# A change to a kernel

A Trainium2 kernel in raw Bass. Each change is traced through the code before it is run; then its result is given, and at the end why.

## The inputs

From the reference program:

~~~python
D_MODEL = 1024
BATCH = 1
SEQ = 1024
DEPTH = 2
DEC_BATCH = 8
DEC_SEQ = 16
PAST_LEN = 256
CHUNK = 64
QBLOCK = 128
N_GROUPS = 4
GROUP_W = D_MODEL // N_GROUPS
MIX_W = N_GROUPS * GROUP_W
EPS = 1e-6
MLA_H = 4
MLA_DN = 64
MLA_DR = 32
MLA_DV = GROUP_W // MLA_H
MLA_R = 128
ROPE_THETA = 10000.0
DIFF_H = 4
DIFF_DH = GROUP_W // (2 * DIFF_H)
SGU_H = 4
SGU_CHUNK = 128
SGU_DC = GROUP_W // SGU_H
GDN_H = 4
GDN_DK = GROUP_W // GDN_H
GDN_DV = GROUP_W // GDN_H
GDN_CONV = 4
GDN_CHUNK = 64
D_FF = 2816
FFN_CONV = 3
T5_BUCKETS = 32
T5_MAX_DIST = 128
IN_COLS = (MLA_H * (MLA_DN + MLA_DR), MLA_R, MLA_DR,
           2 * DIFF_H * DIFF_DH, 2 * DIFF_H * DIFF_DH, 2 * DIFF_H * DIFF_DH,
           GROUP_W, GROUP_W,
           3 * GROUP_W, GROUP_W, GDN_H, GDN_H)
D_IN = sum(IN_COLS)
kernel_name = 'hybrid_streaming_encoder_step'
~~~

The reference program's inputs, by name, type and shape:

~~~text
x_prompt: float32 [1, 1024, 1024]
x_sample: float32 [8, 16, 1024]
cache_mla_latent: float32 [2, 8, 256, 128]
cache_mla_krope: float32 [2, 8, 256, 32]
cache_diff_k: float32 [2, 8, 256, 4, 2, 32]
cache_diff_v: float32 [2, 8, 256, 4, 64]
state_gdn_conv: float32 [2, 8, 3, 768]
state_gdn_s: float32 [2, 8, 4, 64, 64]
state_ffn_conv: float32 [2, 8, 2, 5632]
t5_table: float32 [32, 4]
final_g: float32 [1024]
norm1_g: float32 [2, 1024]
w_in: float32 [2, 1024, 2856]
mla_lat_g: float32 [2, 128]
mla_w_uk: float32 [2, 128, 4, 64]
mla_w_uv: float32 [2, 128, 4, 64]
diff_lam_q1: float32 [2, 32]
diff_lam_k1: float32 [2, 32]
diff_lam_q2: float32 [2, 32]
diff_lam_k2: float32 [2, 32]
diff_sub_g: float32 [2, 64]
sgu_ln_g: float32 [2, 256]
sgu_ln_b: float32 [2, 256]
sgu_w: float32 [2, 4, 128, 128]
sgu_b: float32 [2, 4, 128]
gdn_conv_w: float32 [2, 4, 768]
gdn_a_log: float32 [2, 4]
gdn_dt_bias: float32 [2, 4]
gdn_norm_g: float32 [2, 64]
w_out: float32 [2, 1024, 1024]
norm2_g: float32 [2, 1024]
ffn_w_up: float32 [2, 1024, 5632]
ffn_conv_w: float32 [2, 3, 5632]
ffn_w_down: float32 [2, 2816, 1024]
~~~

## The kernel

This version passes the check below. Parts that the changes do not touch are left out, as marked.

~~~python
from contextlib import ExitStack, contextmanager
import concourse.bass as bass
from concourse import mybir
F32 = mybir.dt.float32
F32R = mybir.dt.float32r
ALU = mybir.AluOpType
ACT = mybir.ActivationFunctionType
AX_X = mybir.AxisListType.X
P = 128
DEPTH = 2
D_MODEL, SEQ, DEC_BATCH, DEC_SEQ, PAST = 1024, 1024, 8, 16, 256
SAMPLE = DEC_BATCH * DEC_SEQ
TOK = SEQ + SAMPLE
KD = D_MODEL // P
TT = TOK // P
PT_TILES = SEQ // P
NB, BLK = 3, TOK // 3
HEADS, HD = 4, 64
# ... lines 19 to 67 left out
    tiles, ups = [], 0
# ... lines 69 to 78 left out
def build(nc, d):
    top = ExitStack()
    with top:
# ... lines 82 to 85 left out
        def at(name, shape, byte, dtype=F32):
            used[name] = used.get(name, 0) + 1
            size = 4
            for n in shape[1:]:
                size *= n
            byte = int(byte)
            assert byte % 32 == 0 and byte + size <= 4 * slab, (name, byte, size)
            return nc.alloc_sbuf_tensor_at(name if used[name] == 1 else f"{name}_{used[name]}", shape, dtype,
                                           offset=base + byte)
        def R(rows, more=0):
            return 49152 + int(rows * ROW) // 32 * 32 + more
# ... lines 97 to 146 left out
        PS = top.enter_context(nc.psum_tensor("PS", [P, 8, 512], F32))
        keep_names = ("w_in0", "w_in1", "w_hi", "w_lo", "x_moved", "kept_out", "out_done", "y_moved", "split_kept0", "split_kept1", "states_out")
        lsem = [top.enter_context(nc.semaphore(n)) for n in keep_names]
        w_loaded, (w_hid, w_lod, x_moved, kept_out, out_done, y_moved, kept0, kept1, states_out) = lsem[0:2], lsem[2:]
        def C(name):
            return cst[:, CC[name][0]:CC[name][1]]
# ... lines 153 to 157 left out
        def K8(name, rows, a=0, b=None):
# ... lines 159 to 171 left out
        def stage(*names):
            with ExitStack() as st:
                sems = [st.enter_context(nc.semaphore(n)) for n in names]
# ... lines 175 to 252 left out
        def bank(n, b, r=P):
# ... lines 254 to 360 left out
        def mla_stage(l):
# ... lines 362 to 368 left out
            with stage("mla_aux", "prod_ready", "freed_a", "freed_v", "lat_sq_ready", "lat_sum", "lat_ready", "kr_ready",
# ... lines 370 to 419 left out
                def _(act):
# ... lines 421 to 432 left out
                    for n in (0, 1):
                        for b in range(NB):
                            act.wait_ge(ready, (QN + n) * NB + b + 1)
                            for e in range(2):
                                ins = act.mul(qT[0:64, 2 * n + e, b * BLK:(b + 1) * BLK],
# ... lines 438 to 446 left out
                def _(dve):
# ... lines 448 to 474 left out
                    for b in range(NB):
# ... lines 476 to 479 left out
                        for hh in range(HEADS):
                            ins = dve.tensor_tensor(qT[64:96, hh, b * BLK:(b + 1) * BLK],
# ... lines 482 to 502 left out
        def diff_stage(l, bias_p):
            halves = at("split_rows", [P, 2, 2, TOK], R(24), F32R)
# ... lines 505 to 508 left out
            with stage("prod_ready", "freed_a", "dv_ready", "dv_freed", "lam_link", "lam_exp", "lam_dot", "bias_in",
# ... lines 510 to 612 left out
                def _(dve):
# ... lines 614 to 646 left out
                    for n in range(DIFF_TILES):
# ... lines 648 to 650 left out
                        for b in range(NB):
# ... lines 652 to 655 left out
                            ins = dve.tensor_tensor(halves[:, n % 2, 1, cols], src[:, cols],
# ... lines 657 to 664 left out
        def expand_stage(kT, val, lat_s):
            with stage("wide_ready", "wide_freed", "turned") as (block, (wready, wfreed, tready)):
                @block.tensor
                def _(pe):
# ... lines 669 to 677 left out
                    pe.transpose(PS[:, 6, 0:P], latT[:, SM], C("ident")).then_inc(tready, 1)
# ... lines 679 to 706 left out
        def prompt_attention(block, sems, comps, q_of, k_of, v_of, Pb, PTb, stat, bias, o_out, minus_lam=None):
            s_ready, max_done, p_done, r_ready, p_scaled, w_ready, pt_ready, pt_done, av_done, o_done, lnk = sems
            units = [(i, hh) for i in range(PT_TILES) for hh in range(HEADS)]
            U = len(units)
            def S(v, c):
# ... lines 712 to 717 left out
            def _(pe):
# ... lines 719 to 737 left out
                def values(v):
                    i, hh = units[v]
                    pe.wait_ge(pt_done, v + 1)
                    if hh == 0 and i >= 2:
                        pe.wait_ge(o_done, i - 1)
# ... lines 743 to 755 left out
            def _(dve):
# ... lines 757 to 769 left out
                for v in range(U):
# ... lines 771 to 780 left out
                    if comps == 2:
                        dve.wait_ge(p_scaled, v + 1)
                        dve.scalar_tensor_tensor(out=Pb[:, v % 2, 0, 0:n], in0=Pb[:, v % 2, 1, 0:n],
                                                 scalar=stat[:, 2, v, 1:2], in1=Pb[:, v % 2, 0, 0:n],
                                                 op0=ALU.mult, op1=ALU.add).then_inc(w_ready, 1)
# ... lines 786 to 790 left out
            def _(act):
                def copy_turned(v):
# ... lines 793 to 796 left out
                    act.copy(PTb[:, v % 2, 0:P * (i + 1)], PTP[:, 0:P * (i + 1)]).then_inc(pt_done, 1)
                def copy_out(i):
                    act.wait_ge(av_done, HEADS * (i + 1))
                    act.copy(o_out[:, :, i * P:(i + 1) * P],
                             PS[:, 6 + i % 2, 0:256].rearrange("p (t q) -> p t q", t=2)).then_inc(o_done, 1)
                for v in range(U):
                    i, hh = units[v]
                    n = P * (i + 1)
                    for c in range(comps):
# ... lines 806 to 808 left out
                        act.activation(Pb[:, v % 2, c, 0:n], S(v, c)[:, 0:n], ACT.Exp, bias=stat[:, 0, v, c:c + 1],
# ... lines 810 to 818 left out
                copy_out(PT_TILES - 1)
        class GdnStart:
            SEMS = ("zeroed", "s0_in", "moved", "decay_ready")
            LAG = 3
            MASKS = ("ident", "tri64", "neg64", "tri16", "neg16")
# ... lines 824 to 838 stand in the diff
                sp.wait_ge(self.zeroed, 1)
                for r in range(2):
                    rows = slice(64 * r, 64 * r + 64)
                    sp.dma_start(self.Sb[rows, :, :, 64 * r:64 * r + 64], d["c_gs"][l, rows]).then_inc(self.s0_in, 16)
                sp.wait_ge(self.moved, 32)
                sp.wait_ge(self.s0_in, 32)
            def decays(self, pe):
                cols8 = PS[:, 3, 384:384 + 8 * TT].rearrange("p (t c) -> p t c", c=8)
                for lo, hi, tri, blk in ((0, PT_TILES, "tri64", "blk64"), (PT_TILES, TT, "tri16", "blk16")):
                    pe.matmul(cols8[:, lo:hi, 0:4], C(tri), gd[:, lo:hi, :], start=True, stop=True)
                    mm = pe.matmul(cols8[:, lo:hi, 4:8], C(blk), gd[:, lo:hi, :], start=True, stop=True)
                mm.then_inc(self.decay_ready, 1)
            def columns(self, dve, link):
                for e, name in enumerate(self.MASKS):
                    for c in range(2):
                        ch = slice(64 * c, 64 * c + 64)
                        dve.tensor_copy(self.near[ch, e, :], C(name)[ch, ch])
                dve.memset(self.vn[:, :], 0.0)
                dve.memset(self.S[:, :, :, :], 0.0)
# ... lines 858 to 860 left out
        def head_norm_stage(parts, div, eps, prepare=None, sums_of=None, load=None, start=None):
# ... lines 862 to 866 left out
            col = at("head_col", [P, TT, 8], R(28))
            eps_c = at("head_eps", [P, TT, 8], R(28, 288))
            with stage("sq_ready", "sum_ready", "back_ready", "norm_done", "head_link", "recip_done", "root_done",
# ... lines 870 to 897 left out
                def _(act):
# ... lines 899 to 907 left out
                    def root(b):
# ... lines 909 to 914 left out
                        act.copy(inv[0:rows, b, :], PS[0:rows, 3, 0:BLK]).then_inc(row_done, 1)
# ... lines 916 to 949 left out
                def _(dve):
# ... lines 951 to 969 left out
                    def apply(b):
                        for n, (src, scale, gate) in enumerate(parts):
                            u = b * tiles + n
                            dve.wait_ge(back_ready, u + 1)
                            ins = dve.scalar_tensor_tensor(out=part(src, b), in0=part(src, b), scalar=scale,
                                                           in1=PS[:, 4 + u % BACK, 0:BLK], op0=ALU.mult, op1=ALU.mult)
                            if gate is not None:
                                link(ins)
                                dve.wait_ge(silu_done, len(gates))
                                ins = dve.tensor_tensor(part(src, b), part(src, b), part(gate, b), ALU.mult)
                            ins.then_inc(norm_done, 1)
# ... lines 981 to 987 left out
        def diff_gdn_stage(l, bias):
            pad = GDN_TAPS - 1
            W, S0 = conv_rows(GDN_TAPS)
            L = W - pad
# ... lines 992 to 1008 left out
            def S(c):
# ... lines 1010 to 1028 left out
            with stage(*names) as (block, sems):
# ... lines 1030 to 1193 left out
                def _(dve):
                    def attention():
# ... lines 1196 to 1208 left out
                        for v in range(U):
# ... lines 1210 to 1215 left out
                            dve.scalar_tensor_tensor(out=Pb[:, v % 2, 0, 0:n], in0=Pb[:, v % 2, 1, 0:n],
                                                     scalar=stat[:, 2, v, 1:2], in1=Pb[:, v % 2, 0, 0:n],
                                                     op0=ALU.mult, op1=ALU.add).then_inc(w_ready, 1)
# ... lines 1219 to 1227 left out
                    def projection():
                        link = Link(dve, glnk)
                        for t in range(ITEMS):
                            n, j = divmod(t - 26, TILE_ITEMS)
                            if 0 <= n < 6 and j % 2 == 0 and j // 2 < GDN_TAPS:
# ... lines 1233 to 1241 left out
                                else:
                                    ins = dve.scalar_tensor_tensor(out=acc[:, 0:L], in0=r[:, j:j + L], scalar=w,
# ... lines 1244 to 1246 left out
                                    else:
                                        ins.then_inc(cdone, 1)
# ... lines 1249 to 1251 left out
                def _(act):
                    def attention():
# ... lines 1254 to 1260 left out
                        def copy_out(m):
                            pair, i = divmod(m, PT_TILES)
                            act.wait_ge(av_done, 2 * (m + 1))
                            act.copy(d_out[:, pair, i * P:(i + 1) * P], PS[:, 5, 0:P]).then_inc(o_done, 1)
# ... lines 1265 to 1283 left out
                    def projection():
                        for t in range(ITEMS):
# ... lines 1286 to 1289 left out
                            if j == 0 and 0 <= u < GDN_TILES * NB:
# ... lines 1291 to 1297 left out
                                if n >= 6:
                                    act.copy(r[:, b * BLK:(b + 1) * BLK], src).then_inc(fa, 1)
                                elif b < 2:
                                    act.copy(r[:, pad + b * BLK:pad + (b + 1) * BLK], src).then_inc(fa, 1)
                                else:
                                    rest = SEQ - 2 * BLK
                                    act.copy(r[:, pad + 2 * BLK:pad + SEQ], src[:, 0:rest])
                                    act.copy(sample_view(r, GDN_TAPS, pad, DEC_SEQ),
# ... lines 1306 to 1310 left out
        def gdn_mix_stage(l, begun):
            order = [0, 2, 1, 3]
            LAG = begun.LAG
            dc, vn, S, Sb, qd = begun.dc, begun.vn, begun.S, begun.Sb, begun.qd
            near = begun.near
            gb = at("g_wide", [P, HEADS, 64], R(22, 0))
            TF = at("T_last", [P, HEADS, 64], R(22, 1024))
            ec = at("exp_col", [P, TT, 8], R(22, 2336))
            LT = at("decay_gap", [P, HEADS, 64], R(22, 2624))
            LTn = at("decay_gap_strict", [P, HEADS, 64], R(22, 3648))
            Er = at("exp_row", [P, 2, P], R(22, 4672))
            kb = at("k_beta", [P, 256], R(22, 7168))
            kt = at("k_tail", [P, LAG, 256], R(22, 9792))
            kbT = at("k_betaT", [P, 2, P], R(22, 12864))
            N0 = at("N_first", [P, HEADS, 64], R(22, 13888))
# ... lines 1326 to 1332 stand in the diff
            ktm = at("k_tail_masked", [P, DEC_BATCH, 256], R(31.3, 8192))
            ws_rows = at("ws_rows", [P, 256], R(31.3, 16384))
            IDENT, TRI, NEG_ = 0, (3, 1), (4, 2)
# ... lines 1336 to 1347 stand in the diff
                halves = (slice(0, 64), slice(64, 128))
                def levels(k):
                    return 4 if k == 0 else 6
                def tile_of(k):
                    return PT_TILES if k == 0 else k - 1
                def levels_before(k, less):
                    return sum(levels(j) - less for j in range(k))
                def chunks_before(k):
                    return 0 if k == 0 else 2 * k - 1
                def states_before(k):
                    return 0 if k == 0 else ROUNDS + 2 * (k - 1)
                def flat(ap):
                    return ap.rearrange("p o i -> p (o i)")
                def powers(s):
                    return W[:, 1 + s % 2]
                def walk(prep, level, scan):
# ... lines 1364 to 1370 stand in the diff
                                level(k, s)
                            if k >= 1:
                                scan(k - 1, s)
                            if prep_step is not None and k + 1 < TT:
                                prep(k + 1, prep_step)
                @block.sync
                def _(sp):
                    sp.wait_ge(st_done, ROUNDS)
                    for r in range(2):
                        rows = slice(64 * r, 64 * r + 64)
                        sp.dma_start(d["o_gs_s"][l, rows], Sb[rows, :, :, 64 * r:64 * r + 64]).then_inc(states_out, 16)
# ... lines 1382 to 1391 stand in the diff
                    for k in range(TT):
                        pool.wait_ge(gap_exp, k + 1)
                        pool.tensor_tensor(LTn[:, :, :], LT[:, :, :], masked(NEG_[int(k >= 1)]),
                                           ALU.mult).then_inc(gap_masked, 1)
                        pool.wait_ge(gap_masked, 2 * k + 1)
                        pool.tensor_tensor(LT[:, :, :], LT[:, :, :], masked(TRI[int(k >= 1)]),
                                           ALU.mult).then_inc(gap_masked, 1)
                        if k == 1:
                            pool.wait_ge(kb_ready, 1)
                            for b in range(DEC_BATCH):
                                ins = pool.tensor_scalar(ktm[:, b, :], kt[:, 0, :], C("batch_of_row")[:, b:b + 1],
                                                         None, ALU.mult)
                            ins.then_inc(ktm_ready, 1)
                        pool.wait_ge(nt0_done, k + 1)
                        pool.wait_ge(power_done, levels_before(k, 0))
                        pool.tensor_tensor(powers(1)[:, :, 64:128], NT0[:, :, :], masked(IDENT),
                                           ALU.add).then_inc(t1_done, 1)
                @block.tensor
                def _(pe):
                    def prep(k, i):
                        t = tile_of(k)
                        cols = slice(t * P, (t + 1) * P)
                        if i == 0:
                            pe.wait_ge(g_wide_ready, k + 1)
                            if k >= 1:
                                pe.wait_ge(n0_done, k)
# ... lines 1418 to 1427 left out
                        elif i == 1:
                            if k >= 1:
                                pe.wait_ge(qk_done, k)
# ... lines 1431 to 1450 left out
                        else:
                            pe.wait_ge(nt0_done, k + 1)
                            pe.wait_ge(qk_done, k + 1)
# ... lines 1454 to 1458 left out
                    def level(k, s):
                        L = levels(k)
                        pe.wait_ge(power_done, levels_before(k, 0) + s)
                        if s == 0:
                            pe.wait_ge(nt0_done, k + 1)
                            pe.wait_ge(n0_done, k + 1)
                            if k >= 1:
                                pe.wait_ge(n_done, levels_before(k, 1))
                        else:
                            pe.wait_ge(n_done, levels_before(k, 1) + s)
                            pe.wait_ge(t1_done, k + 1)
                        lo = 0 if s <= L - 3 else 64
                        hi = 64 if s == 0 else P
                        for o in range(HEADS):
                            for ch in halves:
                                n = N0[ch, o, :] if s == 0 else N[ch, s % 2, o, :]
                                moved = NT0[ch, o, :] if s == 0 else powers(s)[ch, o, lo:hi]
                                mm = pe.matmul(PS[ch, 5, o * P + lo:o * P + hi], n, moved, start=True, stop=True)
                        mm.then_inc(power_ready, 1)
                        if s < L - 1:
                            for o in range(HEADS):
# ... lines 1480 to 1486 stand in the diff
                        if i == 0:
# ... lines 1488 to 1532 stand in the diff
                                    mm = pe.matmul(PS[:, 0, n * P + 16 * b:n * P + 16 * b + 16], Sb[:, b, n, :],
                                                   wT[:, n, bc], start=True, stop=True)
                            mm.then_inc(ws_ready, 1)
# ... lines 1536 to 1555 stand in the diff
                                    for n in range(2):
                                        mm = pe.matmul(PS[:, half, (2 * (b % 2) + n) * P:(2 * (b % 2) + n + 1) * P],
# ... lines 1558 to 1569 stand in the diff
                def _(act):
                    act.activation(flat(ec), flat(dc), ACT.Exp).then_inc(ec_ready, 1)
                    def prep(k, i):
                        if i == 0:
                            act.wait_ge(dec_ready, k + 1)
                            if k >= 1:
                                act.wait_ge(qd_ready, k)
                            act.activation(flat(Er), PS[:, 3, 256:512], ACT.Exp).then_inc(er_done, 1)
                        elif i == 1:
                            act.wait_ge(gap_arg, k + 1)
                            act.activation(LT[:, :, :], LT[:, :, :], ACT.Exp).then_inc(gap_exp, 1)
                        elif i == 2:
                            act.wait_ge(kbT_ready, k + 1)
                            act.copy(flat(kbT), PS[:, 3, 0:256]).then_inc(kbT_done, 1)
                        elif i == 4:
                            act.wait_ge(n0_ready, k + 1)
                            act.copy(flat(N0), PS[:, 3, 0:256]).then_inc(n0_done, 1)
# ... lines 1587 to 1610 stand in the diff
                    link = Link(dve, lnk)
                    def wide(ap):
                        return ap.unsqueeze(2).to_broadcast([P, HEADS, HD])
                    def by_head(ap):
                        return ap.rearrange("p (m e) -> p m e", m=HEADS)
                    def by_side(ap):
                        return ap.rearrange("p (r n) i -> p r (n i)", r=2)
                    def widen(k):
# ... lines 1619 to 1623 left out
                        for o in range(HEADS):
                            hh = order[o]
                            ins = dve.tensor_copy(gb[:, o, :], gd[:, t, hh:hh + 1].to_broadcast([P, 64]))
                        ins.then_inc(g_wide_ready, 1)
                    widen(0)
                    def prep(k, i):
                        t, v = tile_of(k), k % LAG
                        vq = LAG if k == 0 else v
                        cols = slice(t * P, (t + 1) * P)
                        step = 64 if t < PT_TILES else 16
                        if i == 0:
                            dve.wait_ge(er_done, k + 1)
                            for o in range(HEADS):
                                hh = order[o]
                                ins = dve.tensor_scalar(LT[:, o, :], PS[:, 3, o * 64:(o + 1) * 64], dc[:, t, hh:hh + 1],
                                                        0.0, ALU.subtract, ALU.min)
                            ins.then_inc(gap_arg, 1)
                        elif i == 1:
# ... lines 1642 to 1644 left out
                            k_ps, v_ps = PS[:, 4, 0:256], PS[:, 4, 256:512]
                            link(dve.tensor_tensor(by_head(kb[:, :]), by_head(k_ps), wide(beta[:, t, :]), ALU.mult))
                            dve.tensor_tensor(by_head(kt[:, v, :]), by_head(k_ps), wide(ec[:, t, 4:8]), ALU.mult)
                            dve.tensor_tensor(by_head(sol[:, v, 0, :]), by_head(v_ps), wide(beta[:, t, :]), ALU.mult)
# ... lines 1649 to 1675 stand in the diff
                        dve.wait_ge(power_ready, levels_before(k, 0) + s + 1)
                        got = PS[:, 5, :].rearrange("p (o i) -> p o i", o=HEADS)
                        if s == 0:
                            ins = dve.tensor_copy(powers(1)[:, :, 0:64], got[:, :, 0:64])
                        elif s <= L - 3:
                            b = s % 2
                            kept = W[:, 0:b + 2:b + 1, :, 64:128].rearrange("p z o i -> p o z i")
                            ins = dve.tensor_tensor(powers(s + 1).rearrange("p o (z i) -> p o z i", z=2),
                                                    got.rearrange("p o (z i) -> p o z i", z=2), kept, ALU.add)
                        else:
                            out = TF[:, :, :] if s == L - 1 else powers(s + 1)[:, :, 64:128]
                            ins = dve.tensor_tensor(out, got[:, :, 64:128], powers(s)[:, :, 64:128], ALU.add)
                        ins.then_inc(power_done, 1)
                    def add_round(r):
                        dve.wait_ge(st_ready, r + 1)
                        ps = PS[:, r % 2, :].rearrange("p (b n e) -> p b n e", b=2, n=2)
                        for h in range(2):
                            rows = slice(64 * h, 64 * h + 64)
                            for n in range(2):
                                sb = Sb[rows, 2 * r:2 * r + 2, n, rows]
                                ins = dve.tensor_tensor(sb, sb, ps[rows, :, n, rows], ALU.add)
# ... lines 1697 to 1720 stand in the diff
                            for r in range(2):
                                rows = slice(64 * r, 64 * r + 64)
                                for n in range(2):
# ... lines 1724 to 1732 stand in the diff
            o_hi = at("o_hi", [P, KD, TOK], R(27.5), F32R)
            o_lo = at("o_lo", [P, KD, TOK], R(19.5), F32R)
            sq = (at("out_sq_even", [P, BLK], 13696), at("out_sq_odd", [P, BLK], R(19)))
            gain = G("norm2_g")
            pieces = (o_mla, o_diff, o_sgu, y[:, 0:2, :])
            with stage("prod_ready", "added", "o_high", "o_low", "o_low_pool", "sq_ready", "sq_added", "h_hi") as (
# ... lines 1739 to 1744 left out
                def _(pe):
# ... lines 1746 to 1750 left out
                    for u, (n, b) in enumerate(units):
# ... lines 1752 to 1795 left out
                def _(pool):
                    for b in range(NB):
                        low(pool, 0, b).then_inc(olp, 1)
                    for n in range(KD):
                        w_low(pool, OUT_W + n + 2)
                        if n >= 2:
                            for b in range(NB):
# ... lines 1803 to 1805 left out
                                pool.tensor_tensor(ss[:, b, :], ss[:, b, :], sq[i % 2][:, :], ALU.add).then_inc(sqa, 1)
                @block.vector
                def _(dve):
# ... lines 1809 to 1811 left out
                    for u, (n, b) in enumerate(units):
# ... lines 1813 to 1815 left out
                        dve.tensor_tensor(xs, xs, bank(n, b), ALU.add).then_inc(added, 1)
# ... lines 1817 to 1821 left out
        def ffn_stages(l):
            pad = FFN_TAPS - 1
            W, _ = conv_rows(FFN_TAPS)
            L = W - pad
# ... lines 1826 to 1834 left out
            with stage("aux_in", "up_ready", "up_freed", "down_ready", "added",
# ... lines 1836 to 1988 left out
                def _(dve):
# ... lines 1990 to 2023 left out
                    def convolve(c, t):
# ... lines 2025 to 2032 left out
                        for tap in range(1, FFN_TAPS):
                            for a, b in ((0, L // 2), (L // 2, L)):
                                ins = dve.scalar_tensor_tensor(out=acc[:, a:b], in0=row[:, tap + a:tap + b], scalar=w(tap),
# ... lines 2036 to 2058 left out
                    def add(u):
# ... lines 2060 to 2086 left out
        def samples_stage(l, lat_s):
# ... lines 2088 to 2098 left out
            with stage("mla_q_ready", "mla_q_out", "mla_s_ready", "mla_max_done", "mla_p_done", "mla_pn_done",
# ... lines 2100 to 2248 left out
                def _(dve):
# ... lines 2250 to 2279 left out
                    def diff():
# ... lines 2281 to 2286 left out
                        for t in range(2):
                            for hc in range(4):
                                ins = dve.tensor_scalar(
# ... lines 2290 to 2513 left out
def layouts(a):
# ... lines 2515 to 2519 left out
    def tiled(w):
        L, K, N = w.shape
# ... lines 2522 to 2528 left out
    cols = [q[..., 0:64].reshape(DEPTH, D_MODEL, 256), q[..., 64:96].reshape(DEPTH, D_MODEL, P),
            swapped(q[..., 64:96]).reshape(DEPTH, D_MODEL, P), w[:, :, 384:512], kr, swapped(kr), zero,
            w[:, :, 544:800], w[:, :, 800:1056], w[:, :, 1312:1568], w[:, :, 1824:2592], w[:, :, 2592:2848]]
# ... lines 2532 to 2585 left out
    row, col = i[:, None], i[None, :]
# ... lines 2587 to 2593 left out
        same = row // w_ == col // w_
# ... lines 2595 to 2668 left out
~~~

## The check

Each version is built for the chip and then run in the instruction-level simulator with its race detector on. The run must end, and the outputs must be finite and agree with the reference within bounds. A version can fail by a data race, a semaphore race, a deadlock, NaN or inf, wrong values, a read of memory that it has not written, or a refusal by the build. The simulator fills memory that was never written with NaN and refuses most reads of bytes that still belong to an earlier tile. The race detector takes semaphore waits and drains, with what follows from them, as order. Queue order serves between TensorE's matmuls and transposes, except in the row-tile case below; on another engine it does not order a compute instruction's write after an earlier compute instruction's read, whatever the distance. It also counts as data races, when nothing orders them, two engines on one PSUM bank and 32-partition quadrant, reads included; two matmuls from different row tiles of one tiling mode into one bank and quadrant; and two Pool instructions in which different Q7 cores both read or both write the same 16 partitions, the cores being counted from each operand's start partition. A wait on an engine's compute instruction covers its earlier compute instructions. Most reads of SBUF or PSUM bytes last written under another tensor's name are refused, padding included.

## Change 1, to the kernel above

~~~diff
--- before.py
+++ after.py
@@ -824,15 +824,14 @@
             def __init__(self):
                 self.dc = at("decay_col", [P, TT, 8], R(22, 2048))
                 self.vn = at("v_new", [P, 256], R(22, 39680))
-                self.S = at("S", [P, 2, 2, P], R(22, 40704))
+                self.S = at("S", [P, 2, 2, 64], R(22, 40704))
                 self.Sb = at("gdn_Sb", [P, DEC_BATCH, 2, P], R(31.3))
-                self.qd = at("q_decayed", [P, self.LAG + 1, 2, 2, P], R(20))
+                self.qd = at("q_decayed", [P, self.LAG + 1, 2, P], R(20))
                 self.near = at("chunk_masks", [P, 5, 64], R(22, 5696))
             def take(self, sems):
                 self.zeroed, self.s0_in, self.moved, self.decay_ready = sems
             def clear(self, pool):
                 pool.memset(self.Sb[:, :, :, :], 0.0).then_inc(self.zeroed, 1)
-                pool.memset(self.qd[:, :, :, :, :], 0.0)
             def load(self, sp):
                 sp.dma_start(x[:, :, :], x_keep).then_inc(self.moved, 16)
                 sp.dma_start(gate_b[:, :, :], gate_keep).then_inc(self.moved, 16)
@@ -1326,7 +1325,7 @@
             NT0 = at("NT_first", [P, HEADS, 64], R(22, 15936))
             N = at("N_power", [P, 2, HEADS, 64], R(22, 17984))
             W = at("NT_and_T", [P, 3, HEADS, P], R(22, 20032))
-            QK = at("QKT", [P, LAG, HEADS, P], R(22, 26176))
+            QK = at("QKT", [P, LAG, HEADS, 64], R(22, 26176))
             sol = at("sol", [P, LAG, 2, 256], R(22, 32320))
             wT = at("wT", [P, 2, P], R(22, 38464))
             gl = at("g_last", [P, LAG, 2, 8], R(22, 39488))
@@ -1336,12 +1335,12 @@
             names = ("g_wide_ready", "dec_ready", "ec_ready", "er_done",
                      "gap_arg", "gap_exp", "gap_masked", "kv_ready", "kb_ready", "qd_ready", "kbT_ready", "kbT_done",
                      "gk_ready", "nt0_done", "qk_done", "n0_ready", "n0_done", "power_ready", "power_done", "n_ready",
-                     "n_done", "t1_done", "rhs_ready", "sol_done", "wT_ready", "wT_done", "ws_ready", "ws_copied",
+                     "n_done", "t1_done", "rhs_ready", "sol_done", "wT_done", "old_part", "ws_ready", "ws_copied",
                      "ws_turned", "vn_done", "st_ready", "st_done", "o_ready", "o_done", "ktm_ready", "blanked", "gdn_link")
             with stage(*names) as (block, sems):
                 (g_wide_ready, dec_ready, ec_ready, er_done, gap_arg, gap_exp,
                  gap_masked, kv_ready, kb_ready, qd_ready, kbT_ready, kbT_done, gk_ready, nt0_done, qk_done, n0_ready,
-                 n0_done, power_ready, power_done, n_ready, n_done, t1_done, rhs_ready, sol_done, wT_ready, wT_done,
+                 n0_done, power_ready, power_done, n_ready, n_done, t1_done, rhs_ready, sol_done, wT_done, old_part,
                  ws_ready, ws_copied, ws_turned, vn_done, st_ready, st_done, o_ready, o_done, ktm_ready, blanked,
                  lnk) = sems
                 ROUNDS = DEC_BATCH // 2
@@ -1364,7 +1363,7 @@
                     for i in range(5):
                         prep(0, i)
                     for k in range(TT + 1):
-                        for s, prep_step in enumerate((1, 2, 3, None, 4, None, None)):
+                        for s, prep_step in enumerate((1, 2, 3, None, 4, None)):
                             if s == 0 and k + 1 < TT:
                                 prep(k + 1, 0)
                             if k < TT and s < levels(k):
@@ -1382,10 +1381,9 @@
                     sp.wait_ge(st_done, states_before(TT))
                     for r in range(2):
                         rows = slice(64 * r, 64 * r + 64)
-                        sp.dma_start(d["o_gs_p"][l, rows], S[rows, 0, :, 64 * r:64 * r + 64]).then_inc(states_out, 16)
+                        sp.dma_start(d["o_gs_p"][l, rows], S[rows, 0, :, :]).then_inc(states_out, 16)
                 @block.gpsimd
                 def _(pool):
-                    pool.memset(QK[:, :, :, :], 0.0).then_inc(blanked, 1)
                     pool.memset(W[:, 0, :, 64:128], 0.0).then_inc(blanked, 1)
                     def masked(e):
                         return near[:, e, :].unsqueeze(1).to_broadcast([P, HEADS, 64])
@@ -1480,7 +1478,7 @@
                                 for ch in halves:
                                     n = N0[ch, o, :] if s == 0 else N[ch, s % 2, o, :]
                                     nt = NT0[ch, o, :] if s == 0 else powers(s)[ch, o, 0:64]
-                                    mm = pe.matmul(PS[ch, 6, o * 64:(o + 1) * 64], nt, n, start=True, stop=True)
+                                    mm = pe.matmul(PS[ch, 2, o * 64:(o + 1) * 64], nt, n, start=True, stop=True)
                             mm.then_inc(n_ready, 1)
                     def scan(k, i):
                         v = k % LAG
@@ -1488,45 +1486,53 @@
                             pe.wait_ge(power_done, levels_before(k + 1, 0))
                             pe.wait_ge(kb_ready, k + 1)
                             if k >= 1:
-                                pe.wait_ge(sol_done, k)
+                                pe.wait_ge(o_done, k)
+                                pe.wait_ge(st_done, states_before(k))
+                            for c, ch in enumerate(halves):
+                                for n in range(2):
+                                    for r, rows in enumerate(halves):
+                                        hh = 2 * n + r
+                                        mm = pe.matmul(PS[rows, c, n * 64:(n + 1) * 64], sol[ch, v, 1, hh * HD:(hh + 1) * HD],
+                                                       TF[ch, 2 * r + n, :], start=True, stop=True)
+                            mm.then_inc(rhs_ready, 1)
                             for o in range(HEADS):
                                 hh = order[o]
                                 for ch in halves:
-                                    mm = pe.matmul(PS[ch, 7, hh * P:(hh + 1) * P], TF[ch, o, :],
-                                                   sol[ch, v, :, hh * HD:(hh + 1) * HD], start=True, stop=True)
+                                    mm = pe.matmul(PS[ch, 7, hh * HD:(hh + 1) * HD], TF[ch, o, :],
+                                                   sol[ch, v, 0, hh * HD:(hh + 1) * HD], start=True, stop=True)
                             mm.then_inc(rhs_ready, 1)
-                        elif i == 1:
-                            pe.wait_ge(sol_done, k + 1)
-                            if k >= 1:
-                                pe.wait_ge(o_done, k)
-                            for n in range(2):
-                                mm = pe.transpose(PS[:, 2, 256 + n * P:256 + (n + 1) * P],
-                                                  sol[:, v, 1, n * P:(n + 1) * P], C("ident"))
-                            mm.then_inc(wT_ready, 1)
-                        elif i < 6 and k >= 1:
-                            c = (i - 2) // 2
-                            ch = slice(64 * c, 64 * c + 64)
-                            if i % 2 == 0:
+                        elif i < 5 and k >= 1:
+                            c = (i - 1) // 2
+                            ch = halves[c]
+                            if i % 2 == 1:
                                 if c == 0:
                                     pe.wait_ge(wT_done, k + 1)
                                     pe.wait_ge(qd_ready, k + 1)
+                                    pe.wait_ge(sol_done, k + 1)
                                 pe.wait_ge(st_done, states_before(k) + c)
                                 for n in range(2):
-                                    mm = pe.matmul(PS[ch, 0, n * P:(n + 1) * P], wT[:, n, ch], S[:, c, n, :],
-                                                   start=True, stop=True)
+                                    for r, rows in enumerate(halves):
+                                        mm = pe.matmul(PS[ch, r, n * 64:(n + 1) * 64], wT[rows, n, ch], S[rows, c, n, :],
+                                                       start=True, stop=True)
                                 mm.then_inc(ws_ready, 1)
                                 for n in range(2):
-                                    pe.matmul(PS[:, 2, n * P:(n + 1) * P], S[:, c, n, :], qd[:, v, c, n, :],
-                                              start=(c == 0 and n == 0), stop=False, skip_group_check=True)
+                                    for rows in halves:
+                                        mm = pe.matmul(PS[rows, (6, 7)[c], n * 64:(n + 1) * 64], S[rows, c, n, :],
+                                                       qd[rows, v, n, ch], start=(n == 0), stop=False, skip_group_check=True)
+                                if c == 1:
+                                    mm.then_inc(old_part, 1)
                             else:
                                 pe.wait_ge(vn_done, chunks_before(k) + c + 1)
                                 for n in range(2):
-                                    mm = pe.matmul(PS[:, 1, n * P:(n + 1) * P], kt[ch, v, n * P:(n + 1) * P],
-                                                   vn[ch, n * P:(n + 1) * P], start=True, stop=True)
+                                    for r, rows in enumerate(halves):
+                                        hh = slice(n * P + 64 * r, n * P + 64 * r + 64)
+                                        mm = pe.matmul(PS[rows, 1, n * 64:(n + 1) * 64], kt[ch, v, hh], vn[ch, hh],
+                                                       start=True, stop=True)
                                 mm.then_inc(st_ready, 1)
-                        elif i == 2:
+                        elif i == 1:
                             pe.wait_ge(wT_done, 1)
                             pe.wait_ge(qd_ready, 1)
+                            pe.wait_ge(sol_done, 1)
                             for b in range(DEC_BATCH):
                                 bc = slice(16 * b, 16 * b + 16)
                                 for n in range(2):
@@ -1536,20 +1542,21 @@
                             for b in range(DEC_BATCH):
                                 bc = slice(16 * b, 16 * b + 16)
                                 for n in range(2):
-                                    pe.matmul(PS[:, 2, n * P + 16 * b:n * P + 16 * b + 16], Sb[:, b, n, :],
-                                              qd[:, LAG, 0, n, bc], start=(b == 0 and n == 0), stop=False,
+                                    col = n * 64 + 16 * (b % 4)
+                                    pe.matmul(PS[:, (6, 7)[b // 4], col:col + 16], Sb[:, b, n, :],
+                                              qd[:, LAG, n, bc], start=(b % 4 == 0 and n == 0), stop=False,
                                               skip_group_check=True)
-                        elif i == 3:
+                        elif i == 2:
                             pe.wait_ge(ws_copied, 1)
                             for n in range(2):
                                 mm = pe.transpose(PS[:, 1, n * P:(n + 1) * P], ws_rows[:, n * P:(n + 1) * P], C("ident"))
                             mm.then_inc(ws_turned, 1)
-                        elif i < 6:
-                            if i == 4:
+                        elif i < 5:
+                            if i == 3:
                                 pe.wait_ge(vn_done, 1)
                                 pe.wait_ge(ktm_ready, 1)
                             for half in range(2):
-                                r = 2 * (i - 4) + half
+                                r = 2 * (i - 3) + half
                                 if r >= 2:
                                     pe.wait_ge(st_done, r - 1)
                                 for b in (2 * r, 2 * r + 1):
@@ -1558,12 +1565,16 @@
                                                        ktm[:, b, n * P:(n + 1) * P], vn[:, n * P:(n + 1) * P],
                                                        start=True, stop=True)
                                 mm.then_inc(st_ready, 1)
-                        if i == 6:
-                            for r in range(2):
-                                for n in range(2):
-                                    mm = pe.matmul(PS[64 * r:64 * r + 64, 2, n * P:(n + 1) * P],
-                                                   vn[:, n * P + 64 * r:n * P + 64 * r + 64], QK[:, v, 2 * r + n, :],
-                                                   start=False, stop=True, skip_group_check=True)
+                        if i == 5:
+                            pe.wait_ge(vn_done, chunks_before(k + 1))
+                            if k >= 1:
+                                pe.wait_ge(old_part, k)
+                            for n in range(2):
+                                for c, r in ((0, 0), (1, 1), (0, 1), (1, 0)):
+                                    hh = slice(n * P + 64 * r, n * P + 64 * r + 64)
+                                    mm = pe.matmul(PS[halves[r], (6, 7)[c], n * 64:(n + 1) * 64], vn[halves[c], hh],
+                                                   QK[halves[c], v, 2 * r + n, :], start=False, stop=True,
+                                                   skip_group_check=True)
                             mm.then_inc(o_ready, 1)
                     walk(prep, level, scan)
                 @block.scalar
@@ -1587,24 +1598,23 @@
                     def level(k, s):
                         if s < levels(k) - 1:
                             act.wait_ge(n_ready, levels_before(k, 1) + s + 1)
-                            act.copy(flat(N[:, (s + 1) % 2]), PS[:, 6, 0:256]).then_inc(n_done, 1)
+                            act.copy(flat(N[:, (s + 1) % 2]), PS[:, 2, 0:256]).then_inc(n_done, 1)
                     def scan(k, i):
                         t = tile_of(k)
                         v = k % LAG
                         if i == 0:
-                            act.wait_ge(rhs_ready, k + 1)
-                            act.copy(sol[:, v, :, :].rearrange("p k (h e) -> p h k e", h=HEADS),
-                                     PS[:, 7, :].rearrange("p (h k e) -> p h k e", h=HEADS, k=2)).then_inc(sol_done, 1)
-                        elif i == 1:
-                            act.wait_ge(wT_ready, k + 1)
-                            act.copy(flat(wT), PS[:, 2, 256:512]).then_inc(wT_done, 1)
-                        elif i == 2 and k == 0:
+                            act.wait_ge(rhs_ready, 2 * k + 1)
+                            act.copy(wT[:, :, :].rearrange("p n (c i) -> p n c i", c=2),
+                                     PS[:, 0:2, 0:P].rearrange("p c (n i) -> p n c i", n=2)).then_inc(wT_done, 1)
+                            act.wait_ge(rhs_ready, 2 * k + 2)
+                            act.copy(sol[:, v, 0, :], PS[:, 7, 0:256]).then_inc(sol_done, 1)
+                        elif i == 1 and k == 0:
                             act.wait_ge(ws_ready, 1)
                             act.copy(ws_rows[:, :], PS[:, 0, 0:256]).then_inc(ws_copied, 1)
-                        elif i == 6:
+                        elif i == 5:
                             act.wait_ge(o_ready, k + 1)
-                            act.copy(y[:, 0:2, t * P:(t + 1) * P],
-                                     PS[:, 2, 0:256].rearrange("p (n i) -> p n i", n=2)).then_inc(o_done, 1)
+                            act.copy(y[:, 0:2, t * P:(t + 1) * P].rearrange("p n (c i) -> p n c i", c=2),
+                                     PS[:, 6:8, 0:P].rearrange("p c (n i) -> p n c i", n=2)).then_inc(o_done, 1)
                     walk(prep, level, scan)
                 @block.vector
                 def _(dve):
@@ -1649,27 +1659,21 @@
                             dve.tensor_tensor(by_head(sol[:, v, 1, :]), by_head(kb[:, :]), wide(ec[:, t, 0:4]), ALU.mult
                                               ).then_inc(kb_ready, 1)
                         elif i == 2:
-                            for c in range(2 if t < PT_TILES else 1):
-                                ch = slice(64 * c, 64 * c + 64) if t < PT_TILES else slice(0, P)
-                                dve.tensor_tensor(qd[:, vq, c, :, ch], y[:, 0:2, cols][:, :, ch], Er[:, :, ch], ALU.mult)
+                            dve.tensor_tensor(qd[:, vq], y[:, 0:2, cols], Er[:, :, :], ALU.mult)
                             dve.tensor_copy(gl[:, v, :, 0:P // step], Er[:, :, :].rearrange(
                                 "p n (c i) -> p n c i", i=step)[:, :, :, step - 1]).then_inc(qd_ready, 1)
                         elif i == 3:
                             dve.wait_ge(gk_ready, k + 1)
                             dve.wait_ge(gap_masked, 2 * k + 2)
                             if k == 0:
-                                dve.wait_ge(blanked, 2)
+                                dve.wait_ge(blanked, 1)
                             else:
                                 dve.wait_ge(t1_done, k)
                             gk = PS[:, 3:5, :]
                             dve.tensor_tensor(by_side(NT0), gk[:, :, 0:P], by_side(LTn), ALU.mult
                                               ).then_inc(nt0_done, 1)
-                            for ch in halves:
-                                ins = dve.tensor_tensor(
-                                    QK[ch, v, :, ch].rearrange("p (r n) i -> p r n i", r=2),
-                                    gk[ch, :, P:2 * P].rearrange("p r (n i) -> p r n i", n=2),
-                                    LT[ch, :, :].rearrange("p (r n) i -> p r n i", r=2), ALU.mult)
-                            ins.then_inc(qk_done, 1)
+                            dve.tensor_tensor(by_side(QK[:, v]), gk[:, :, P:2 * P], by_side(LT), ALU.mult
+                                              ).then_inc(qk_done, 1)
                             widen(k + 1)
                     def level(k, s):
                         L = levels(k)
@@ -1697,24 +1701,23 @@
                         ins.then_inc(st_done, 1)
                     def scan(k, i):
                         v = k % LAG
-                        if k >= 1 and i in (2, 4):
-                            c = i // 2 - 1
-                            ch = slice(64 * c, 64 * c + 64)
+                        if k >= 1 and i in (1, 3):
+                            c = i // 2
+                            ch = halves[c]
                             dve.wait_ge(ws_ready, chunks_before(k) + c + 1)
-                            dve.tensor_tensor(vn[ch, :], sol[ch, v, 0, :], PS[ch, 0, 0:256],
+                            dve.tensor_tensor(vn[ch, :].rearrange("p (n r e) -> p n r e", n=2, r=2),
+                                              sol[ch, v, 0, :].rearrange("p (n r e) -> p n r e", n=2, r=2),
+                                              PS[ch, 0:2, 0:P].rearrange("p r (n e) -> p n r e", n=2),
                                               ALU.subtract).then_inc(vn_done, 1)
-                        elif k >= 1 and i in (3, 5):
+                        elif k >= 1 and i in (2, 4):
                             c = i // 2 - 1
                             dve.wait_ge(st_ready, states_before(k) + c + 1)
-                            for r in range(2):
-                                rows = slice(64 * r, 64 * r + 64)
-                                for n in range(2):
-                                    ins = dve.scalar_tensor_tensor(
-                                        out=S[rows, 1 - c, n, rows], in0=S[rows, c, n, rows],
-                                        scalar=gl[rows, v, n, c:c + 1],
-                                        in1=PS[rows, 1, n * P + 64 * r:n * P + 64 * r + 64], op0=ALU.mult, op1=ALU.add)
+                            for n in range(2):
+                                ins = dve.scalar_tensor_tensor(
+                                    out=S[:, 1 - c, n, :], in0=S[:, c, n, :], scalar=gl[:, v, n, c:c + 1],
+                                    in1=PS[:, 1, n * 64:(n + 1) * 64], op0=ALU.mult, op1=ALU.add)
                             ins.then_inc(st_done, 1)
-                        elif k == 0 and i == 3:
+                        elif k == 0 and i == 2:
                             dve.wait_ge(ws_turned, 1)
                             dve.tensor_tensor(vn[:, :], sol[:, v, 0, :], PS[:, 1, 0:256],
                                               ALU.subtract).then_inc(vn_done, 1)
@@ -1724,9 +1727,9 @@
                                     sb = Sb[rows, :, n, rows]
                                     link(dve.tensor_tensor(sb, sb, gl[rows, v, n, :].unsqueeze(2
                                                            ).to_broadcast([64, 8, 64]), ALU.mult))
-                        elif k == 0 and i in (4, 5):
-                            add_round(2 * (i - 4))
-                            add_round(2 * (i - 4) + 1)
+                        elif k == 0 and i in (3, 4):
+                            add_round(2 * (i - 3))
+                            add_round(2 * (i - 3) + 1)
                     walk(prep, level, scan)
         def out_stage(l):
             units = [(n, b) for n in range(KD) for b in range(NB)]
~~~

### Trace

1. Hunks in order.
- `GdnStart`: `S` shrinks to [P,2,2,64], `qd` to [P,4,2,P]; the Pool memset of `qd` goes.
- `QK` shrinks to [P,LAG,HEADS,64].
- Semaphore `wT_ready` is dropped, `old_part` added.
- `walk`: six steps (s = 0..5) instead of seven.
- The `o_gs_p` DMA reads all of `S[rows, 0]`; the `QK` memset and one `blanked` increment go.
- `level`: the N power moves from bank 6 to bank 2 (PE and ACT).
- PE `scan` 0: waits on `o_done`, `st_done` replace `sol_done`; wT by matmul into banks 0, 1; sol into bank 7, columns 0:256; two `rhs_ready` increments.
- PE `scan` 1..4: 64×64 tiles; ws in bank r, old output part in bank 6 or 7, state in bank 1.
- Sample path (k = 0): indices shift by one, output into banks 6, 7.
- PE `scan` 5: 64×64 tiles into banks 6, 7, waits on `vn_done`, `old_part`.
- ACT and DVE: readers and writers follow the new layouts; `blanked` wait becomes 1.

2. Removed blocks. `qd[:, vq]` is now written whole by `dve.tensor_tensor(qd[:, vq], y..., Er...)`, and `by_side(QK[:, v])` writes [P,2,128], all of slot v. Neither needs zeros. `blanked` has one increment and `wait_ge(blanked, 1)`. DVE still clears the smaller `S` in `columns`. The dropped `pe.wait_ge(sol_done, k)` guarded bank 7; `o_done >= k` is incremented by a later ACT instruction than the sol copy of tile k-1, and a wait covers earlier ones. Closed.

3. Counts. TT = 9; `levels` is at most 6, so s = 0..5 suffices. `rhs_ready` gains 2 per tile: ACT waits 1, 2 for k = 0; 9, 10 for k = 4; 17, 18 for k = 8. `old_part` gains 1 per k >= 1 and is awaited as k. `vn_done` at i = 5: `chunks_before(1)` = 1, `chunks_before(2)` = 3, `chunks_before(9)` = 17; DVE gives 1 + 2·8 = 17. `st_done`: 4 rounds, then 2 per tile, 20 in all = `states_before(9)`. All agree.

4. Cycle? In each step the order is level(k,s), scan(k-1,s), prep, except that at s = 0 prep(k+1,0) comes first. PE `scan(j,0)` needs `o_done >= j` from ACT `scan(j-1,5)`, issued in the previous trip after `o_ready`; `st_done` from DVE `scan(j-1,4)`. `wT_done` and `sol_done` come from ACT `scan(j,0)`, needing only `rhs_ready`. Every wait points to an earlier step; no deadlock.

5. Row tiles in `scan` 0. First group: `PS[rows, c, ...]`, operands start at partition 64c. Row tile c writes bank c only, so the two row tiles never share a bank. Second group: `PS[ch, 7, ...]` with operands on `ch`: row tile c writes quadrants of half c only. Is bank 7 half 0 ordered after its previous writers (tile k-1, i = 5, row tile 64)? `pe.wait_ge(o_done, k)` follows from `o_ready` on the last of them. Are banks 0, 1 free? Previous writers are the state matmuls and ws of tile k-1, read by DVE; `st_done >= states_before(k)` is DVE's last scan instruction of that tile. For k = 1 that is 4, the last `add_round`. Closed.

6. `scan(k,1)`, c = 0. ws writes `PS[0:64, r, 0:128]` from row tile r. Earlier writers of bank 0 and 1 came from row tiles 0 and 1 in step 5; `wT_done >= k+1` orders them and ACT's read. The old part writes `PS[rows, 6]` from row tile `rows`: diagonal, disjoint quadrants. Bank 6's last access, ACT's y copy, is covered by `o_done`.

7. `scan(k,2)`, c = 0. State matmuls write `PS[rows, 1, 0:128]`, both halves, from row tile 0. Bank 1 half 0 was written by ws from row tile 64 and read by DVE; `vn_done >= chunks_before(k)+1` orders both. `scan(k,3)`: ws writes `PS[64:128, r]`; bank 1 half 1 is ordered by `st_done >= states_before(k)+1`. The old part writes bank 7, whose sol was read by ACT: `sol_done >= k+1` at i = 1. `scan(k,4)`: row tile 64 writes bank 1, both halves, after `vn_done` for c = 1, which follows ws on half 1 and the state read on half 0. No pair is left open.

8. `scan(k,5)`. For each n the four matmuls are (c,r) = (0,0), (1,1), (0,1), (1,0): bank 6 always from row tile 0, bank 7 always from row tile 64. Within the group no bank is shared across row tiles. Earlier cross-tile writers: bank 6 half 1 by the old part from row tile 64, bank 7 half 0 by the old part from row tile 0. `old_part` sits on the last matmul of c = 1, and `pe.wait_ge(old_part, k)` covers both. For k = 0 the old part is a 128-row matmul, another tiling mode; `vn_done >= 1` follows from `ws_turned`, a later PE instruction, so it is ordered anyway.

9. Written bits. The Trainium skill, PSUM — Partial Sum Buffer, states that a starting matmul clears the bits of the whole bank on the quadrants it writes, and that others add where set and overwrite where clear. Old part: `start=(n == 0)` for each `rows`: n = 0 starts on half 0 and half 1 separately, n = 1 overwrites columns 64:128 with bits clear. Does any start hit banks 6, 7 before i = 5? `level` now uses banks 5 and 2; the printed `prep` readers use 3 and 4. Lines 1418 to 1458, with PE `prep` targets, are left out. For k = 0: start at b = 0 (bank 6) and b = 4 (bank 7); col = n·64 + 16(b%4) tiles 0:128 without overlap. i = 5 then accumulates on set bits.

10. Bank 2. PE writes N at step s after `n_done >= levels_before(k,1)+s`, or `levels_before(k,1)` at s = 0, the same guard as before; the scan no longer uses bank 2.

11. Values. wT: `sol1.T @ TF` equals the transpose of the old `TF.T @ sol1`; head 2n+r sits at TF slot 2r+n, since `order` = [0,2,1,3] gives order[2r+n] = 2n+r. ACT maps bank c, column n·64+i to `wT[:, n, c·64+i]`. ws bank r column n·64+e matches DVE's "p r (n e) -> p n r e" against vn column n·128+r·64+e. State: `PS[rows,1,n·64:]` holds head (n,r) on the partitions of `S[rows, c, n]`; `gl[:, v, n, c]` is per partition. Output: `QK[halves[c], v, 2r+n]` matches `by_side` slots; y column c·64+i comes from bank 6+c. For samples, token 16b+j lies in bank 6 + b//4 at 16(b%4)+j, consistent. `Sb` stays block-diagonal, so full `qd` rows are right.

12. Operands. DVE instructions have one PSUM input each; in the vn subtraction all operands start on `ch`. Patterns have three free dims, fp32 throughout. `sol[:, v, 1]` is now read by PE only; its rewrite three tiles later in DVE `prep(k+3,1)` comes after DVE waited on `ws_ready` of tile k, or on `ws_turned` for k = 0. `wT` is rewritten by ACT after `rhs_ready` of the next tile, a later PE instruction than its readers. ACT's y copy of banks 6, 7 meets no other engine until `o_done`.

13. Weighing. No fault was found on the printed lines. The riskiest new access is the accumulation at i = 5 into bank 6 half 1 and bank 7 half 0 from a different row tile than the old part, closed by `pe.wait_ge(old_part, k)`; next is bank 1's reuse, closed by `vn_done` and `st_done`. The forecast is a pass, with a race on a left-out line as the residual risk.

Verdict before the run: it passes the check (chance of passing: 82 in 100).

### Result

The version passed the check. It also gave the right result on a Trainium2 chip.

## Why change 1 passed

A near version failed with a data race:

~~~text
PsumBankConflict: PSUM bank conflict (core 0): PE WRITE(PS) and the earlier PE WRITE(PS) both use PSUM bank 7, partitions 0-31, and nothing orders them: the earlier instruction is PE instruction #4467 and engine PE is only synchronized with PE instructions through #4464. PSUM collision: two Tensor Engine matmuls from different row tiles (stationary operands at SBUF partitions 0 and 64, tiling mode 64x64) write the same PSUM bank quadrant (partitions 0-63 and 0-63) without ordering. The PE array runs different row tiles of one tiling mode concurrently; on trn2 this is NRT error 1004 (PSUM_COLLISION) at 4 or more fp32 columns per matmul and silently wrong sums at 1-2 columns.
[cut]
~~~

From that version to this one (the hunks that bear on the fault; 4 others are left out):

~~~diff
--- before.py
+++ after.py
@@ -1336,10 +1336,10 @@
                      "gap_arg", "gap_exp", "gap_masked", "kv_ready", "kb_ready", "qd_ready", "kbT_ready", "kbT_done",
                      "gk_ready", "nt0_done", "qk_done", "n0_ready", "n0_done", "power_ready", "power_done", "n_ready",
-                     "n_done", "t1_done", "rhs_ready", "sol_done", "wT_done", "ws_ready", "ws_copied",
+                     "n_done", "t1_done", "rhs_ready", "sol_done", "wT_done", "old_part", "ws_ready", "ws_copied",
                      "ws_turned", "vn_done", "st_ready", "st_done", "o_ready", "o_done", "ktm_ready", "blanked", "gdn_link")
             with stage(*names) as (block, sems):
                 (g_wide_ready, dec_ready, ec_ready, er_done, gap_arg, gap_exp,
                  gap_masked, kv_ready, kb_ready, qd_ready, kbT_ready, kbT_done, gk_ready, nt0_done, qk_done, n0_ready,
-                 n0_done, power_ready, power_done, n_ready, n_done, t1_done, rhs_ready, sol_done, wT_done,
+                 n0_done, power_ready, power_done, n_ready, n_done, t1_done, rhs_ready, sol_done, wT_done, old_part,
                  ws_ready, ws_copied, ws_turned, vn_done, st_ready, st_done, o_ready, o_done, ktm_ready, blanked,
                  lnk) = sems
@@ -1518,6 +1518,8 @@
                                 for n in range(2):
                                     for rows in halves:
-                                        pe.matmul(PS[rows, (2, 7)[c], n * 64:(n + 1) * 64], S[rows, c, n, :],
-                                                  qd[rows, v, n, ch], start=(n == 0), stop=False, skip_group_check=True)
+                                        mm = pe.matmul(PS[rows, (6, 7)[c], n * 64:(n + 1) * 64], S[rows, c, n, :],
+                                                       qd[rows, v, n, ch], start=(n == 0), stop=False, skip_group_check=True)
+                                if c == 1:
+                                    mm.then_inc(old_part, 1)
                             else:
                                 pe.wait_ge(vn_done, chunks_before(k) + c + 1)
@@ -1566,8 +1568,10 @@
                         if i == 5:
                             pe.wait_ge(vn_done, chunks_before(k + 1))
+                            if k >= 1:
+                                pe.wait_ge(old_part, k)
                             for n in range(2):
                                 for c, r in ((0, 0), (1, 1), (0, 1), (1, 0)):
                                     hh = slice(n * P + 64 * r, n * P + 64 * r + 64)
-                                    mm = pe.matmul(PS[halves[r], (2, 7)[c], n * 64:(n + 1) * 64], vn[halves[c], hh],
+                                    mm = pe.matmul(PS[halves[r], (6, 7)[c], n * 64:(n + 1) * 64], vn[halves[c], hh],
                                                    QK[halves[c], v, 2 * r + n, :], start=False, stop=True,
                                                    skip_group_check=True)
~~~

The most exposed place is the accumulation at `i == 5` of PE `scan`. With (c, r) = (1, 0) it writes `PS[halves[0], 7, ...]` from `vn[halves[1], hh]`, the row tile at partition 64. The same bank and partitions 0-63 were written at i = 3 by the old-part matmul from `S[rows, c, n, :]` with `rows` = 0:64, the row tile at partition 0. The rule, given by the check and the message: queue order does not order two matmuls from different row tiles of one tiling mode into one bank and quadrant. The Trainium skill, PSUM — Partial Sum Buffer, states the same and leaves the synchronisation to software.

In the near version `ws_ready` was incremented before the old-part matmuls, and `vn_done`, for k >= 1 the only semaphore that PE `scan` awaits at i = 4 and i = 5, stems from `ws_ready`. In tiles 1 to 7 the c = 1 old part was still covered, because `level(k + 1, 5)`, issued before `scan(k, 5)`, waits on `power_done`, which follows from the matmuls of `level(k + 1, 4)`, issued after i = 3. In the last tile, k = TT - 1, `walk` issues no `level`, so there the c = 1 old part was uncovered. The message fits: bank 7, partitions 0-31, stationary operands at 0 and 64, PE synchronised through #4464 while the earlier writer is #4467, likely the third of the four old-part matmuls (n = 1, rows 0:64).

`mm.then_inc(old_part, 1)` on the last old-part matmul and `pe.wait_ge(old_part, k)` close it. The c = 0 old part was already ordered, because `vn_done` for c = 1 follows a later `ws_ready`.

The trace in hindsight. Step 8 decided it: it named bank 7 half 0, written from row tile 0 by the old part and then from row tile 64, and closed it with `pe.wait_ge(old_part, k)`, the line the near version lacked. Step 8 credits `old_part` with bank 6 half 1 as well; that holds, though `vn_done >= chunks_before(k + 1)` already orders that pair. Step 9 rested on left-out PE `prep` lines, inferring banks 3 and 4 from the readers; the pass and the right values on the chip settle that no starting matmul there clears the bits of banks 6 and 7 before `i == 5`.

To carry over. When matmuls are split into 64×64 tiles and one accumulation into a PSUM bank half is fed from different row tiles, find the semaphore that PE waits on and check that its increment sits on or after the last earlier matmul from the other row tile; an increment placed just before that group does not cover it.
